# Two-layer trunk of gated feed-forward blocks and a two-branch mixer

A Trainium2 kernel in Tile, and a series of changes to it. Each change is traced through the code, then its result is given.

Each of the two layers runs an `ffn`, a `mixer` and a second `ffn` on a residual `h` that stays in SBUF. Weights stream through five `wraw` tiles (some half pieces of an `ffn` through the tags `y0` to `y3`), and `prep` splits each half piece into `whi` and `wlo`, which `take` hands out in the order of `plan` for three-product matmuls. Inside the mixer the string `ORDER` fixes the order of the units, and `_layout` packs the weight pieces in that same order. The `slots` tags have one slot each and are reused by successive tiles, `s2` has nine slots, and two PSUM pools give four `acc` and four `tr` banks. Data dependencies and slot releases order the engines; a unit that is split in two, such as a gate or `ssd`, keeps its tiles between its halves.

## The inputs

The reference program's inputs, by name, type and shape:

~~~text
x: float32 [1, 256, 1024]
ffn1_norm: float32 [2, 1024]
ffn1_w_in: float32 [2, 1024, 5632]
ffn1_w_out: float32 [2, 2816, 1024]
mix_norm: float32 [2, 1024]
w_in: float32 [2, 1024, 11312]
ssm_conv_w: float32 [2, 4, 3072]
ssm_conv_b: float32 [2, 3072]
ssm_dt_bias: float32 [2, 32]
ssm_a_log: float32 [2, 32]
ssm_d: float32 [2, 32]
ssm_norm: float32 [2, 2048]
ssm_w_branch: float32 [2, 2048, 1024]
dn_conv_w: float32 [2, 4, 3072]
dn_dt_bias: float32 [2, 8]
dn_a_log: float32 [2, 8]
dn_norm: float32 [2, 128]
dn_w_branch: float32 [2, 1024, 1024]
w_out: float32 [2, 1024, 1024]
ffn2_norm: float32 [2, 1024]
ffn2_w_in: float32 [2, 1024, 5632]
ffn2_w_out: float32 [2, 2816, 1024]
final_norm: float32 [1024]
~~~

## The kernel

This version passes the check below. Parts that the changes do not touch are left out, as marked.

~~~python
from contextlib import ExitStack
import concourse.bass as bass
import concourse.tile as tile
from concourse import mybir
from concourse._compat import with_exitstack
F32 = mybir.dt.float32
F32R = mybir.dt.float32r
I32 = mybir.dt.int32
AF = mybir.ActivationFunctionType
ALU = mybir.AluOpType
AX = mybir.AxisListType
PSUM = bass.MemoryType.PSUM
DRAM = bass.MemoryType.DRAM
P = 128
D = 1024
S = 256
DEPTH = 2
FF = 2816
EPS = 1e-6
KT = D // P
FC = FF // 256
GS = 4
LPW = 48 * 5 + 16 + 1
RPW = 112
CW = 7 * P
PRI = 400
NRAW = 5
NSPL = 5
START = 2
PLACES = 6 * [40]
TURN = (17, 19)
FFN = "f" + 8 * "c" + "A" + 4 * "c" + "A" + 4 * "c" + "A" + 2 * "c" + "A" + 2 * "c" + "BdBBBddddd"
PAIRS = [(1, 2), (3, 4), (5, 6), (7, 8)]
DIRECT = [0, 1, 18, 19, 20, 21]
ORDER = """
z20 s z10 z11 s z21 s M k1 k0 q1 k2 k3 K1 K0 q3 q0 K3 K2 v0 q2 I Q0 I Q3 I z30 v1 z31 Q2 v2 V0 I v3
V1 I V3 I Q1 V2 d0 R R R b3 R b2 b0 R b1 R d2 R x00 R d1 x01 R d3 R R P R g100 g101 D0 S0 x10 T0 D1
x11 g110 g111 S1 x20 T1 o x21 N D2 y S2 D3 x30 x31 T2 g000 g010 g001 S3 g011 T3
""".split()
@with_exitstack
def trunk_kernel(ctx, tc, x, wst, wsm, norms, lpar, rpar, cst, out):
    nc = tc.nc
    V, A, G, PE = nc.vector, nc.scalar, nc.gpsimd, nc.tensor
    cpool = ctx.enter_context(tc.tile_pool(name="cpool", bufs=1))
    wpool = ctx.enter_context(tc.tile_pool(name="wpool", bufs=1))
    slots = ctx.enter_context(tc.tile_pool(name="slots", bufs=1))
    s2 = ctx.enter_context(tc.tile_pool(name="s2", bufs=9))
    sm = ctx.enter_context(tc.tile_pool(name="sm", bufs=1))
    accp = ctx.enter_context(tc.tile_pool(name="accp", bufs=4, space=PSUM))
    trp = ctx.enter_context(tc.tile_pool(name="trp", bufs=4, space=PSUM))
    dram = ctx.enter_context(tc.tile_pool(name="dram", bufs=2, space=DRAM))
    def act(o, i, func=AF.Copy, **kw):
        return A.activation(out=o, in_=i, func=func, **kw)
    def tt(o, a, b, op):
        return V.tensor_tensor(out=o, in0=a, in1=b, op=op)
    def stt(o, a, s, b, op0, op1):
        return V.scalar_tensor_tensor(out=o, in0=a, scalar=s, in1=b, op0=op0, op1=op1)
    def ts(o, a, s1, op0, sc2=None, op1=None):
        if op1 is None:
            return V.tensor_scalar(out=o, in0=a, scalar1=s1, scalar2=None, op0=op0)
        return V.tensor_scalar(out=o, in0=a, scalar1=s1, scalar2=sc2, op0=op0, op1=op1)
    def f(ap):
        return ap.bitcast(F32)
    def tmp2(name):
        return s2.tile([P, 512], F32, tag="s2", name=name)
    def trb(name):
        return trp.tile([P, 512], F32, tag="tr", name=name)
    def accb(name):
        return accp.tile([P, 512], F32, tag="acc", name=name)
    def small(shape, name, bufs=2):
        return sm.tile(shape, F32, tag=name, name=name, bufs=bufs)
    n_dram = 2 * wst.shape[0]
    mix = (n_dram - 2 * DEPTH * (4 * FC + 22)) // DEPTH
    plan, stream = [], []
    def plan_plain(j, n):
        for i in range(j, j + n):
            stream.append(("w", i))
            plan.append(("d", [len(stream) - 1], len(stream)))
        return j + n
    def plan_ffn(j):
        o, j2, held = j + 4 * FC, j + 4 * FC + 22, []
        for kind in FFN:
            if kind in "fc":
                j = plan_plain(j, 4 if kind == "f" else 2)
            elif kind == "d":
                o = plan_plain(o, 1)
            elif kind == "A":
                y = len(stream)
                stream.extend([("y", o), ("w", o + 1), ("w", o + 2)])
                plan.append(("q0", (y, y, y + 1), y + 2))
                plan.append(("q1", (y, y + 1, y + 2), y + 3))
                plan.append(("q2", (y + 1, y, y + 2), y + 3))
                plan.append(("q3", (y, o + 3), y + 3))
                held.append((y, o + 2))
                o += 4
            else:
                y, b22 = held.pop(0)
                stream.append(("w", b22))
                plan.append(("q4", (len(stream) - 1,), len(stream)))
                stream.append(("w", b22 + 1))
                plan.append(("q5", (len(stream) - 1,), len(stream)))
                plan.append(("q6", (y,), len(stream)))
        return j2
    j0 = 0
    for _ in range(DEPTH):
        j0 = plan_ffn(plan_plain(plan_ffn(j0), mix))
    assert j0 == n_dram
    n_raw = len(stream)
    limit = []
    for _, _, need in plan:
        m, room = need, NRAW
        while m < n_raw:
            room -= stream[m][0] == "w"
            if not room:
                break
            m += 1
        limit.append(m)
    n_forms = len(plan)
    state = {"loaded": 0, "prepped": 0, "taken": 0, "last": None, "hold": False, "behind": {}, "late": {}, "first": 0, "turns": {}, "first_chunk": False, "cap": n_forms}
    raws, halves = {}, {}
    def tile_of(i):
        return wst[i // 2, :, (i % 2) * 1024 :][:, 0:1024]
    def add_to(r, i):
        G.dma_start(out=r[:], in_=tile_of(i), accum_op=ALU.add)
    def load(j):
        kind, i = stream[j][:2]
        if kind == "+":
            add_to(raws[stream[j][2]], i)
            return
        if kind == "y":
            r = slots.tile([P, 1024], F32, tag=f"y{state['first']}", name="wsum")
            state["first"] = (state["first"] + 1) % 4
        else:
            r = wpool.tile([P, 1024], F32, tag="wraw", name="wraw", bufs=NRAW)
        with ExitStack() as behind:
            if kind != "w":
                behind.enter_context(tc.issue_after(state["last"].ins))
            state["last"] = nc.sync.dma_start(r[:], tile_of(i))
        raws[j] = r
    def prep(i):
        kind, js, _ = plan[i]
        hi = wpool.tile([P, 1024], F32R, tag="whi", name="whi", bufs=NSPL)
        lo = wpool.tile([P, 1024], F32R, tag="wlo", name="wlo", bufs=NSPL)
        r = raws[js[0]]
        with ExitStack() as behind:
            for ins in state["behind"].pop(i, ()):
                behind.enter_context(tc.issue_after(ins))
            state["whi"] = act(hi[:], r[:])
            if kind in ("q1", "q2"):
                to, by = (raws[k][:] for k in js[1:])
                tt(to, to, by, ALU.add)
            if i in state["late"]:
                behind.enter_context(tc.issue_after(state["late"].pop(i).ins))
            tt(lo[:], r[:], f(hi[:]), ALU.subtract)
        if kind == "q0":
            tt(r[:], r[:], raws[js[2]][:], ALU.add)
        elif kind == "q3":
            add_to(r, js[1])
        for k in {"q0": (), "q1": (), "q2": js[::2], "q3": ()}.get(kind, (js[0],)):
            raws.pop(k)
        halves[i] = (hi, lo)
    def ahead(key, n, fn):
        while state[key] < n:
            fn(state[key])
            state[key] += 1
    def take():
        j = state["taken"]
        state["taken"] = j + 1
        ahead("loaded", limit[min(j + NSPL, n_forms) - 1], load)
        ahead("prepped", min(j + 1 if state["hold"] else j + NSPL, n_forms, state["cap"]), prep)
        return halves.pop(j)
    def rsqrt(o, v, shape):
        state["pow"] = G.tensor_tensor(out=o, in0=v, in1=mhalf[:, 0:1].to_broadcast(shape), op=ALU.pow)
    def norm_vec(i):
        nw = cpool.tile([P, D], F32, tag="nw", name="nw")
        with tc.issue_after(state["last"].ins):
            nc.sync.dma_start(nw[:], norms[i].partition_broadcast(P))
        return [nw[:, n * 512 : (n + 1) * 512] for n in range(2)]
    h = cpool.tile([P, 2, D], F32, name="h")
    cs = cpool.tile([P, CW], F32, name="cs")
    row = slots.tile([1, D], F32, tag="y0", name="row")
# ... lines 182 to 191 left out
    U = cs[:, P : 2 * P]
    UU = cs[:, P : 3 * P]
    LIMN = cs[:, 3 * P : 3 * P + 64]
    LIMT = cs[:, 3 * P + 64 : 4 * P]
    SEL = [cs[:, 4 * P : 5 * P], cs[:, 5 * P : 6 * P]]
    LAST = cs[:, 6 * P : 7 * P]
    mhalf = cpool.tile([P, 1], F32, name="mhalf")
    V.memset(mhalf[:], -0.5)
    one = cpool.tile([1, P], F32, name="one")
# ... lines 201 to 204 left out
    Y = [cpool.tile([P, 512], F32, name=f"Y{i}") for i in range(2)]
    for y in Y:
        G.memset(y[:], 0.0)
    uW = cpool.tile([P, KT * 2 * S + 64], F32R, name="uW")
    uT = uTh = uTl = None
    places = list(PLACES)
    def place_input():
        nonlocal uT, uTh, uTl
        o = places.pop(0)
        uT = uW[:, o : o + KT * 2 * S].rearrange("p (k o t) -> p k o t", k=KT, o=2)
        uTh, uTl = uT[:, :, 0], uT[:, :, 1]
    def rstd_of(t):
        ss = small([P, 2], "ss")
        for n in range(2):
            junk = tmp2("junk")
            state["square"] = act(junk[:], h[:, t, n * 512 : (n + 1) * 512], AF.Square, scale=1.0 / 32.0, accum_out=ss[:, n : n + 1])
        z = small([P, 2], "zz")
        ts(z[:, 0:1], ss[:, 0:1], ss[:, 1:2], ALU.add, EPS, ALU.add)
        rsqrt(z[:, 1:2], z[:, 0:1], [P, 1])
        return z[:, 1:2]
# ... lines 225 to 231 left out
        def turn(n):
            bank = trb("hnT")
            for k in range(4):
                PE.transpose(bank[:, k * P : (k + 1) * P], hns[n][:, k * P : (k + 1) * P], ident)
            oh = uTh[:, 4 * n : 4 * n + 4, t * P : (t + 1) * P]
            ol = uTl[:, 4 * n : 4 * n + 4, t * P : (t + 1) * P]
            bv = bank[:].rearrange("p (k t) -> p k t", k=4)
            return [act(oh, bv), tt(ol, bv, f(oh), ALU.subtract)]
# ... lines 240 to 279 left out
    def mm3(ps, lh, ll, rh, rl, start, stop):
        PE.matmul(ps, lh, rh, start=start, stop=False)
        PE.matmul(ps, lh, rl, start=False, stop=False)
        return PE.matmul(ps, ll, rh, start=False, stop=stop)
    def mm3w(ps, wh, wl, mh, ml, start, stop, cut=False):
        PE.matmul(ps, wh, mh, start=start, stop=False)
        if cut:
            PE.matmul(ps[:, :P], wh, ml[:, :P], start=False, stop=False)
            PE.matmul(ps[:, P:], wh, ml[:, P:], start=False, stop=False)
        else:
            PE.matmul(ps, wh, ml, start=False, stop=False)
        PE.matmul(ps, wl, mh, start=False, stop=stop)
# ... lines 292 to 360 left out
    def residual(po, nw):
        def add(t):
            banks = [(po[t][n][:], n * 512) for n in range(2)]
            if nw is None and t == 1:
                banks.append((po[2][:, 0:256], 768))
            for bank, c0 in banks:
                hv = h[:, t, c0 : c0 + bank.shape[-1]]
                ins = stt(hv, bank, 0.5, hv, ALU.mult, ALU.add)
            return ins
        if nw is None:
            return add
        norm_in(nw, add)
    def close(po, stat, n_k, nw):
        out_chunks(po, stat, list(range(2)), n_k - 1, group=2)
        out_chunks(po, stat, list(range(2, n_k - NSPL)), n_k - 1)
        state["hold"] = True
        out_chunks(po, stat, list(range(n_k - NSPL, n_k)), n_k - 1, group=NSPL, split=nw is None)
        return residual(po, nw)
    def block_products(todo, begin, end):
        for bank, st, prs in todo:
            wh, wl = take()
            for i, p in enumerate(prs):
                sh, sl = st(p)
                c = slice(i * 512, (i + 1) * 512)
                mm3(bank[:], sh, sl, wh[:, c], wl[:, c], begin and i == 0, end and i == 1)
# ... lines 386 to 388 left out
        def onto(o, u):
            G.dma_start(out=o, in_=u[:], accum_op=ALU.add)
# ... lines 391 to 401 left out
    def close_blocks(po, stat, sums, pb, nw):
# ... lines 403 to 419 left out
        if nw is None:
            po.append(trb("tail"))
        out_chunks(po, stat, direct, direct[-1], group=NSPL, split=nw is None, first=False)
        return residual(po, nw)
    def ffn(nxt):
        gh = [slots.tile([P, 8, S], F32R, tag=t_, name="gh") for t_ in ("sA", "sB", "sC")]
        gl = [slots.tile([P, 8, S], F32R, tag=t_, name="gl") for t_ in ("sD", "sE", "sF")]
        bsa = slots.tile([P, 2, 2, 3, P], F32R, tag="sG", name="bsa")
        bsb = slots.tile([P, 16, P], F32R, tag="sH", name="bsb")
        bsc = slots.tile([P, 4, 2, P], F32R, tag="sI", name="bsc")
        bsd = s2.tile([P, 2, 2, P], F32R, tag="s2", name="bsd")
        bsb3 = bsb[:, 0:12].rearrange("p (i o j) t -> p i o j t", i=2, o=2)
        bsb1 = bsb[:, 12:16].rearrange("p (i o) t -> p i o t", i=2)
        def sums(p, j):
            q, i = (p - 1) // 2, (p - 1) % 2
            if j < 3:
                b = (bsa[:], bsb3)[q % 2]
                return b[:, i, 0, j, :], b[:, i, 1, j, :]
            b = (bsc[:, 0:2], bsc[:, 2:4], bsb1, bsd[:])[q]
            return b[:, i, 0, :], b[:, i, 1, :]
# ... lines 440 to 455 left out
        def split(k0, bv):
            oh = gh[k0 // 8][:, k0 % 8 : k0 % 8 + 2, :]
            ol = gl[k0 // 8][:, k0 % 8 : k0 % 8 + 2, :]
            act(oh, bv)
            tt(ol, bv, f(oh), ALU.subtract)
        def stat(k, t):
            return (gh[k // 8][:, k % 8, t * P : (t + 1) * P], gl[k // 8][:, k % 8, t * P : (t + 1) * P])
# ... lines 463 to 471 left out
        for c in range(FC - 1):
            g2 = tmp2("g2")
            for a in range(2):
# ... lines 475 to 477 left out
                sg = s2.tile([P, S], F32, tag="ca", name="sg", bufs=2)
# ... lines 479 to 504 left out
    def mixer(l, nxt):
        with tc.issue_after(state["last"].ins):
            wsr = slots.tile([P, KT, 48], F32, tag="y3", name="wsr")
            nc.sync.dma_start(wsr[:], wsm[l])
            rp = cpool.tile([P, RPW], F32, tag="rp", name="rp")
            nc.sync.dma_start(rp[:], rpar[l].partition_broadcast(P))
            lp = cpool.tile([P, LPW], F32, tag="lp", name="lp")
# ... lines 512 to 519 left out
        def tok_unit(key, part, done):
            if part != 1:
                open_[key] = [accb("t0"), accb("t1")]
            tok_chunk(open_[key], range(KT) if part is None else range(4 * part, 4 * part + 4))
            if part != 0:
                for t in range(2):
                    done(t, open_[key][t])
        def z_unit(g, part):
            if part != 1:
                yz[g] = slots.tile([P, 2, 512], F32, tag=f"y{g}", name="yz")
            tok_unit(("z", g), part, lambda t, ps: act(yz[g][:, t, :], ps[:], AF.Silu))
        def conv(ps, ti, dest, bias):
            cp = lp[:, 5 * ti : 5 * ti + 5]
            ca = s2.tile([P, S], F32, tag="ca", name="ca", bufs=2)
            if bias:
                act(ca[:], ps, AF.Identity, scale=cp[:, 3:4], bias=cp[:, 4:5])
            else:
                act(ca[:], ps, AF.Copy, scale=cp[:, 3:4])
            for j in range(1, 4):
                stt(ca[:, j:], ps[:, : S - j], cp[:, 3 - j : 4 - j], ca[:, j:], ALU.mult, ALU.add)
            act(dest, ca[:].rearrange("p (c i) -> p c i", c=4), AF.Silu)
        z_unit(0, None)
        wsc = cpool.tile([P, KT, 2, 48], F32R, tag="wsc", name="wsc")
# ... lines 543 to 550 left out
        rows = sm.tile([40, 2, P], F32, tag="rows", name="rows", bufs=1)
        rdram = dram.tile([40, S], F32, tag="rdram", name="rdram")
        gbt = []
        def scalars():
# ... lines 555 to 562 left out
            smT = s2.tile([96, S], F32, tag="s2", name="smT")
# ... lines 564 to 572 left out
            scr = s2.tile([P, 5, 2, 40], F32, tag="s2", name="scr")
            xb, ax, z, s_, q_ = (scr[:, i] for i in range(5))
            tt(xb, pv[:, :, 0:40], rp[:, None, 0:40].to_broadcast([P, 2, 40]), ALU.add)
            act(dq[:, :, 8:16], pv[:, :, 40:48], AF.Tanh, scale=0.5)
# ... lines 577 to 579 left out
            with tc.issue_after(act(z, ax, AF.Exp, scale=-1.0).ins):
                act(ea[:], alog, AF.Exp)
            ts(s_, z, 2.0, ALU.add)
            V.reciprocal(out=s_, in_=s_)
            tt(s_, s_, z, ALU.mult)
            tt(q_, s_, s_, ALU.mult)
            ts(z, q_, 1.0 / 15.0, ALU.mult)
            for d_ in (13.0, 11.0, 9.0, 7.0, 5.0, 3.0):
                stt(z, z, 1.0 / d_, q_, ALU.add, ALU.mult)
            stt(z, z, 1.0, s_, ALU.add, ALU.mult)
            ts(ax, xb, 0.0, ALU.max)
            stt(sp[:], z, 2.0, ax, ALU.mult, ALU.add)
# ... lines 592 to 616 left out
        kP = slots.tile([P, 4, 4, 2, 64], F32, tag="sA", name="kP")
        qP = slots.tile([P, 4, 4, 2, 64], F32, tag="sB", name="qP")
        Q = slots.tile([P, 16, P], F32, tag="sC", name="Q")
        AT = slots.tile([P, 16, P], F32, tag="sD", name="AT")
        T = slots.tile([P, 16, P], F32, tag="sE", name="T")
        TT = slots.tile([P, 16, P], F32, tag="sF", name="TT")
# ... lines 623 to 625 left out
        dT = slots.tile([P, 16, 64], F32, tag="sI", name="dT")
        dN = slots.tile([P, 16, 64], F32, tag="y3", name="dN")
        kd = slots.tile([P, 3, 4, P], F32, tag="sG", name="kd")
        vb = slots.tile([P, 4, 4, P], F32, tag="sH", name="vb")
# ... lines 630 to 637 left out
        def masks():
            for hp in range(4):
                gb = s2.tile([P, 2, 4, 64], F32, tag="s2", name="gb")
# ... lines 641 to 667 left out
        def turned(src, hp):
            bank = trb("turned")
            for c in range(4):
                PE.transpose(bank[:, c * P : (c + 1) * P], src[:, hp, c].rearrange("p a i -> p (a i)"), ident)
            nb = small([P, 4], "nb")
            junk = tmp2("x2")
            for c in range(4):
                sl = slice(c * P, (c + 1) * P)
                act(junk[:, sl], bank[:, sl], AF.Square, accum_out=nb[:, c : c + 1])
            return bank, nb
        def own(bank, x, y, hp):
            for c in range(4):
                for a in range(2):
                    PE.matmul(
                        bank[64 * a : 64 * a + 64, c * 64 : (c + 1) * 64], x[:, hp, c, a, :], y[:, hp, c, a, :],
                        start=True, stop=True,
                    )
        qev = {}
        def k_unit(hp):
# ... lines 687 to 690 left out
            def rest():
# ... lines 692 to 699 left out
                kk = s2.tile([P, 4, 64], F32, tag="s2", name="kk")
# ... lines 701 to 716 left out
            def rest():
                _, nb = turned(qP, hp)
                ts(oe[:, hp], nb[:], EPS, ALU.add, EPS * 128.0, ALU.mult)
                qkb = trb("qkb")
                own(qkb, kP, qP, hp)
                for a in range(2):
                    rows_ = slice(64 * a, 64 * a + 64)
                    qk = qkb[rows_, 0:256].rearrange("p (c i) -> p c i", c=4)
                    tt(AT[rows_, 4 * hp : 4 * hp + 4, rows_], dT[rows_, 4 * hp : 4 * hp + 4], qk, ALU.mult)
                yield
            return rest()
        def v_unit(hp):
            ps = accb("vv")
            chan_chunk(ps, hp == 2)
            vP = s2.tile([P, 4, 2, 64], F32, tag="s2", name="vP")
            for a in range(2):
                conv(ps[:, a * S : (a + 1) * S], 16 + 2 * hp + a, vP[:, :, a, :], False)
            def rest():
                vtb = trb("vtb")
                for c in range(4):
                    PE.transpose(vtb[:, c * P : (c + 1) * P], vP[:, c].rearrange("p a i -> p (a i)"), ident)
                for c in range(4):
                    act(vb[:, c, hp, :], vtb[:, c * P : (c + 1) * P], scale=c2[:, hp, c : c + 1])
                yield
            return rest()
        def invert():
            dq1 = dram.tile([P, 16, 16], F32, tag="dq1", name="dq1")
            dq2 = dram.tile([P, 2, 16, 16], F32, tag="dq2", name="dq2")
# ... lines 745 to 747 left out
            X = s2.tile([P, 16, 16], F32, tag="s2", name="X")
            X2 = s2.tile([P, 2, 16, 16], F32, tag="s2", name="X2")
# ... lines 750 to 768 left out
            def half_mm(bank, i, lhsT, rhs, w=64):
                for r in (0, 64):
                    PE.matmul(bank[r : r + 64, i * w : (i + 1) * w], lhsT[:, r : r + 64], rhs, start=True, stop=True)
# ... lines 772 to 820 left out
        def recur():
            St = slots.tile([P, 2, 4, P], F32, tag="sI", name="St")
# ... lines 823 to 878 left out
                so = small([P, 4], "so")
                V.tensor_reduce(out=so[:], in_=o2[:].rearrange("p (h d) -> p h d", h=4), axis=AX.X, op=ALU.add)
                stt(so[:], so[:], 1.0 / 128.0, oe[:, :, c], ALU.mult, ALU.add)
                rsqrt(so4[:, c], so[:], [P, 4])
                yield
                tt(vb[:, c], vb[:, c], so4[:, c, :, None].to_broadcast([P, 4, P]), ALU.mult)
        def drain(g):
            for _ in g:
                pass
        def zd_unit(hp):
            ps = accb("zd")
            chan_chunk(ps)
            act(late["zdT"][:, 2 * hp : 2 * hp + 2, :].rearrange("p h t -> p (h t)"), ps[:], AF.Silu)
        def bc_unit(i, dst):
            ps = accb("bc")
            chan_chunk(ps)
            for a in range(2):
                conv(ps[:, a * S : (a + 1) * S], 24 + 2 * i + a, dst[:, 2 * i + a].rearrange("p (c i) -> p c i", c=4), True)
        late = {}
        def bcm(i):
            if "BC" not in late:
                late["BC"] = slots.tile([P, 8, S], F32, tag="sC", name="BC")
            bc_unit(i, late["BC"])
        def zdm(i):
            if "zdT" not in late:
                late["zdT"] = slots.tile([P, 8, S], F32, tag="sE", name="zdT")
            zd_unit(i)
        def ssd_pre():
            BT, CT = late["BC"][:, 0:4], late["BC"][:, 4:8]
            cbt = slots.tile([P, 3 * GS, P], F32, tag="sF", name="cbt")
            late["cbx"] = cbx = cbt[:, 2 * GS :]
            late["cbm"] = cbm = cbt[:, : 2 * GS].rearrange("p (g t) l -> p g t l", g=GS)
            for g in range(GS):
                cbb = trb("cbb")
                PE.matmul(cbb[:, 0 : 2 * P], BT[:, g, 0:P], CT[:, g, :], start=True, stop=True)
                PE.matmul(cbb[:, 2 * P : 3 * P], BT[:, g, P : 2 * P], CT[:, g, P : 2 * P], start=True, stop=True)
                tt(
                    cbm[:, g],
                    cbb[:].rearrange("p (t o l) -> p t o l", t=2, o=2)[:, :, 0, :],
                    U[:, None, :].to_broadcast([P, 2, P]),
                    ALU.mult,
                )
                act(cbx[:, g], cbb[:, P : 2 * P])
            yield
        xsT = {}
        decs = {}
        def decay(g):
            dc = slots.tile([P, 8, 2, P], F32, tag=("sA", "sB")[g % 2], name="dc")
            nc.sync.dma_start(
                dc[:].rearrange("p h t l -> p (h t l)"),
                rdram[8 * g : 8 * g + 8].rearrange("a b -> (a b)").partition_broadcast(P),
            )
            tt(
                dc[:], dc[:],
                ac[:, :, 8 * g : 8 * g + 8].rearrange("p t h -> p h t")[:, :, :, None].to_broadcast([P, 8, 2, P]),
                ALU.subtract,
            )
            dv = dc[:].rearrange("p h t l -> p (h t l)")
            ts(dv, dv, 0.0, ALU.min)
            act(dv, dv, AF.Exp)
            tt(dc[:], dc[:], late["cbm"][:, g, None].to_broadcast([P, 8, 2, P]), ALU.mult)
            decs[g] = dc
        def xs_unit(g, i):
            if i == 0:
                xsT[g] = slots.tile([P, 4, S], F32, tag=("sG", "sI")[g % 2], name="xsT")
            ps = accb("xs")
            chan_chunk(ps, (g, i) == (2, 0))
            for a in range(2):
                conv(
                    ps[:, a * S : (a + 1) * S], 32 + 4 * g + 2 * i + a,
                    xsT[g][:, 2 * i + a].rearrange("p (c i) -> p c i", c=4), True,
                )
        def ssd(g):
            dc = decs[g]
            hs = slice(8 * g, 8 * g + 8)
            def bc8(ap):
                return ap[:, :, None].to_broadcast([P, 8, 64])
            def v8(ap):
                return ap.rearrange("p (h d) -> p h d", h=8)
            xd, xt = [], []
            for t in range(2):
                xb_ = trb("xsb")
                for k in range(4):
                    PE.transpose(xb_[:, k * P : (k + 1) * P], xsT[g][:, k, t * P : (t + 1) * P], ident)
                d1 = tmp2("xD")
                d2 = tmp2("xdt")
                tt(v8(d1[:]), v8(xb_[:]), bc8(dsk[:, hs]), ALU.mult)
                tt(v8(d2[:]), v8(xb_[:]), bc8(sp[:, t, hs]), ALU.mult)
                xd.append(d1)
                xt.append(d2)
            xe = tmp2("xe")
            tt(v8(xe[:]), v8(xt[0][:]), bc8(dE[:, hs]), ALU.mult)
            yield
            for t in range(2):
                yb = trb("ydb")
                for hh in range(8):
                    for r in (0, 64):
                        PE.matmul(
                            yb[r : r + 64, hh * 64 : (hh + 1) * 64], dc[:, hh, t, r : r + 64],
                            xt[t][:, hh * 64 : (hh + 1) * 64], start=True, stop=True,
                        )
                tt(xd[t][:], xd[t][:], yb[:], ALU.add)
            yob = trb("yob")
            PE.matmul(yob[:], late["cbx"][:, g, :], xe[:], start=True, stop=True)
            yo = tmp2("yo")
            tt(v8(yo[:]), v8(yob[:]), bc8(eA[:, hs]), ALU.mult)
            tt(xd[1][:], xd[1][:], yo[:], ALU.add)
            ss = small([P, 2], "sss")
            for t in range(2):
                yv = yz[g][:, t, :]
                tt(yv, yv, xd[t][:], ALU.mult)
                jk = tmp2("jk")
                act(jk[:], yv, AF.Square, accum_out=ss[:, t : t + 1])
            ts(ss[:], ss[:], 1.0 / 512.0, ALU.mult, EPS, ALU.add)
            rr = small([P, 2], "srr")
            rsqrt(rr[:], ss[:], [P, 2])
            for t in range(2):
                yv = yz[g][:, t, :]
                act(yv, yv, scale=rr[:, t : t + 1])
            yield
        tg = {}
        def gate(s_, n, part):
            if s_ not in tg:
                tg[s_] = slots.tile([P, 2, D], F32, tag=("sA", "sD")[s_], name="tg")
            v = tg[s_][:, :, n * 512 : (n + 1) * 512]
            tok_unit(("g", s_, n), part, lambda t, ps: act(v[:, t, :], ps[:], AF.Tanh, scale=0.5))
        brT = {}
        def dn_T(hp):
            bank = trb("oT")
            bv = bank[:].rearrange("p (a c i) -> p a c i", a=2, c=4)
            for c in range(4):
                PE.transpose(bv[:, :, c, :], vb[:, c, hp, :], ident)
            og = tmp2("og")
            stt(og[:], bank[:], dnw, late["zdT"][:, 2 * hp : 2 * hp + 2, :].rearrange("p h t -> p (h t)"), ALU.mult, ALU.mult)
            oh = s2.tile([P, 2, S], F32R, tag="s2", name="bh")
            ol = s2.tile([P, 2, S], F32R, tag="s2", name="bl")
            act(oh[:].rearrange("p a t -> p (a t)"), og[:])
            tt(ol[:].rearrange("p a t -> p (a t)"), og[:], f(oh[:]).rearrange("p a t -> p (a t)"), ALU.subtract)
            brT[("d", hp)] = (oh, ol)
        def ss_T(j):
            bank = trb("yT")
            g, k0 = j // 2, (j % 2) * 2
            for k in range(2):
                for t in range(2):
                    c0 = (k0 + k) * P
                    PE.transpose(bank[:, k * S + t * P : k * S + (t + 1) * P], yz[g][:, t, c0 : c0 + P], ident)
            oh = s2.tile([P, 2, S], F32R, tag="s2", name="bh")
            ol = s2.tile([P, 2, S], F32R, tag="s2", name="bl")
            for k in range(2):
                w = snw[:, 2 * j + k : 2 * j + k + 1]
                act(oh[:, k], bank[:, k * S : (k + 1) * S], scale=w)
                stt(ol[:, k], bank[:, k * S : (k + 1) * S], w, f(oh[:, k]), ALU.mult, ALU.subtract)
            brT[("s", j)] = (oh, ol)
        def branch(kind, n, mk, tail=1):
            ps = [[accb("b"), accb("b")] for _ in range(2)]
            held = {}
            def stat(k, t):
                oh, ol = held[k // 2]
                return oh[:, k % 2, t * P : (t + 1) * P], ol[:, k % 2, t * P : (t + 1) * P]
            made = 1
            for j0 in list(range(n - tail)) + [n - tail]:
                js = range(j0, j0 + (tail if j0 == n - tail else 1))
                while made < min(js[-1] + 2, n):
                    mk(made)
                    made += 1
                for j in js:
                    held[j] = brT.pop((kind, j))
                out_chunks(ps, stat, [2 * j + i for j in js for i in range(2)], 2 * n - 1, group=2 * len(js))
            return ps
        def dn_branch():
            ps = branch("d", 4, dn_T)
            m = tg[1]
            for t in range(2):
                for n in range(2):
                    sl = slice(n * 512, (n + 1) * 512)
                    stt(m[:, t, sl], m[:, t, sl], 1.0, ps[t][n][:], ALU.add, ALU.mult)
        sc, inv, rc = scalars(), invert(), recur()
        units = {"k": k_unit, "q": q_unit, "v": v_unit}
        rests, heads = {}, {}
        def step(name):
            kind, arg = name[0], name[1:]
            num = [int(c) for c in arg if c.isdigit()]
            if kind == "z":
                z_unit(num[0], num[1])
            elif kind in "kqv":
                rests[name] = units[kind](*num)
            elif kind in "KQV":
                drain(rests[name.lower()])
            elif kind == "s":
                next(sc, None)
            elif kind == "M":
                masks()
            elif kind == "I":
                next(inv, None)
            elif kind == "R":
                next(rc, None)
            elif kind == "b":
                bcm(*num)
            elif kind == "d":
                zdm(*num)
            elif kind == "x":
                xs_unit(*num)
            elif kind == "P":
                drain(ssd_pre())
            elif kind == "D":
                decay(*num)
            elif kind == "g":
                gate(*num)
            elif kind == "S":
                heads[num[0]] = ssd(*num)
                next(heads[num[0]])
            elif kind == "T":
                drain(heads[num[0]])
            elif kind == "o":
                dn_T(0)
            elif kind == "y":
                ss_T(0)
            elif kind == "N":
                dn_branch()
        for name in ORDER:
            step(name)
        m = tg[1]
        ps = branch("s", 8, ss_T)
        mh = slots.tile([P, KT, S], F32R, tag="sE", name="mh")
        ml = slots.tile([P, KT, S], F32R, tag="sH", name="ml")
        def merge(t):
            for n in range(2):
                sl = slice(n * 512, (n + 1) * 512)
                mt = tmp2("mt")
                stt(mt[:], tg[0][:, t, sl], 1.0, ps[t][n][:], ALU.add, ALU.mult)
                tt(m[:, t, sl], m[:, t, sl], mt[:], ALU.add)
                bank = trb("mT")
                for k in range(4):
                    PE.transpose(bank[:, k * P : (k + 1) * P], m[:, t, n * 512 + k * P : n * 512 + (k + 1) * P], ident)
                oh = mh[:, 4 * n : 4 * n + 4, t * P : (t + 1) * P]
                ol = ml[:, 4 * n : 4 * n + 4, t * P : (t + 1) * P]
                bv = bank[:].rearrange("p (k t) -> p k t", k=4)
                act(oh, bv)
                tt(ol, bv, f(oh), ALU.subtract)
        for t in range(2):
            with tc.high_priority(offset=PRI):
                merge(t)
        po = [[accb("o"), accb("o")] for _ in range(2)]
        def stat(k, t):
            return mh[:, k, t * P : (t + 1) * P], ml[:, k, t * P : (t + 1) * P]
        close(po, stat, 8, nxt)
    norm_first(nw0)
    for l in range(DEPTH):
        ffn(norm_vec(3 * l + 1))
        mixer(l, 3 * l + 2)
        add = ffn(norm_vec(3 * l + 3) if l + 1 < DEPTH else None)
    nw = norm_vec(3 * DEPTH)
    for t in range(2):
        add(t)
        cuts = ((0, 512), (512, 1024)) if t == 0 else ((0, 512), (512, 768), (768, 1024))
        ss = small([P, 4], "ssf", 1) if t else small([P, 2], "ss")
        o = tmp2("fo"), tmp2("fo")
        for i, (c0, c1) in enumerate(cuts):
            junk = tmp2("junk")
            act(junk[:, : c1 - c0], h[:, t, c0:c1], AF.Square, scale=1.0 / 32.0, accum_out=ss[:, i : i + 1])
            n = c0 // 512
            tt(o[n][:, c0 - 512 * n : c1 - 512 * n], h[:, t, c0:c1], nw[n][:, c0 - 512 * n : c1 - 512 * n], ALU.mult)
            if i == 1 and t:
                tt(ss[:, 3:4], ss[:, 0:1], ss[:, 1:2], ALU.add)
        z = small([P, 2], "zz")
        ts(z[:, 0:1], ss[:, i : i + 1], ss[:, 3:4] if t else ss[:, 0:1], ALU.add, EPS, ALU.add)
        rsqrt(z[:, 1:2], z[:, 0:1], [P, 1])
        ts(o[0][:], o[0][:], z[:, 1:2], ALU.mult)
        act(o[1][:], o[1][:], scale=z[:, 1:2])
        nc.sync.dma_start(out[t * P : (t + 1) * P, 0:512], o[0][:])
        (nc.scalar if t else nc.sync).dma_start(out[t * P : (t + 1) * P, 512:1024], o[1][:])
def _layout(inp):
    import numpy as np
    f32 = np.float32
    def cols(w):
        n = w.shape[1] // 512
        a = w.reshape(2, 4, P, n, 512)
        return a.transpose(3, 0, 2, 1, 4).reshape(2 * n, P, 2048)
    def chans(w):
        n = w.shape[1] // 256
        return w.reshape(8, P, n, 256).transpose(2, 1, 0, 3).reshape(n, P, 2048)
    def rows(w):
        n = w.shape[0] // 256
        return w.reshape(n, 2, P, 1024).transpose(0, 2, 1, 3).reshape(n, P, 2048)
    def blocks(w):
        a = w.reshape(2 * FC, P, 2, 512)
        out, direct, prs = [], list(DIRECT), list(PAIRS)
        for kind in FFN:
            if kind == "d":
                out.append(a[direct.pop(0)].reshape(P, 1024))
            elif kind == "A":
                two = prs.pop(0)
                for r, c in ((0, 0), (0, 1), (1, 1), (1, 0)):
                    out.append(np.concatenate([a[2 * p + r, :, c] for p in two], axis=1))
        return np.stack(out).reshape(FC, 2, P, 1024).transpose(0, 2, 1, 3).reshape(FC, P, 2048)
    wst, wsm, lpar, rpar, norms = [], [], [], [], []
    for l in range(DEPTH):
        def ffn(wi, wo):
            gate, up = wi[:, :FF], wi[:, FF:]
            wst.append(cols(np.concatenate([gate[:, :256], up[:, :256]], axis=1)))
            both = np.stack([gate[:, 256:].reshape(D, -1, P), up[:, 256:].reshape(D, -1, P)], axis=2)
            wst.append(chans(both.reshape(D, -1)))
            wst.append(blocks(wo))
        ffn(inp["ffn1_w_in"][l], inp["ffn1_w_out"][l])
        w = inp["w_in"][l]
        o = 0
        parts = []
        for s in (2048, 3072, 32, 3072, 1024, 8, 8, 1024, 1024):
            parts.append(w[:, o : o + s])
            o += s
        z_s, xbc, dt_s, qkv, z_d, b_d, a_d, g_s, g_d = parts
        zs, kc, qc, vc = cols(z_s), chans(qkv[:, 1024:2048]), chans(qkv[:, :1024]), chans(qkv[:, 2048:])
        xc, zd, gs, gd = chans(xbc[:, :2048]), chans(z_d), cols(g_s), cols(g_d)
        pieces = {"N": rows(inp["dn_w_branch"][l])}
        pieces.update({f"z{g}{i}": zs[2 * g + i : 2 * g + i + 1] for g in range(GS) for i in range(2)})
        for key, w, n in (("k", kc, 4), ("q", qc, 4), ("v", vc, 4), ("d", zd, 4), ("b", chans(xbc[:, 2048:]), 4)):
            pieces.update({f"{key}{i}": w[i : i + 1] for i in range(n)})
        pieces.update({f"x{g}{i}": xc[2 * g + i : 2 * g + i + 1] for g in range(GS) for i in range(2)})
        for s, w in enumerate((gs, gd)):
            pieces.update({f"g{s}{n}{i}": w[2 * n + i : 2 * n + i + 1] for n in range(2) for i in range(2)})
        wst += [zs[:2]] + [pieces[name] for name in ORDER if name in pieces]
        wst.append(rows(inp["ssm_w_branch"][l]))
        wst.append(rows(inp["w_out"][l]))
        ffn(inp["ffn2_w_in"][l], inp["ffn2_w_out"][l])
        wsm.append(np.concatenate([dt_s, a_d, b_d], axis=1).reshape(KT, P, 48).transpose(1, 0, 2))
        cw = np.zeros((48, P, 5), f32)
        dc = inp["dn_conv_w"][l]
        sc = inp["ssm_conv_w"][l]
        sb = inp["ssm_conv_b"][l]
        order = [(dc, 1024, 8, None), (dc, 0, 8, None), (dc, 2048, 8, None), (sc, 2048, 8, sb), (sc, 0, 16, sb)]
        i = 0
        for cwt, c0, n, bias in order:
            for j in range(n):
                sl = slice(c0 + j * P, c0 + (j + 1) * P)
                cw[i, :, :4] = cwt[:, sl].T
                if bias is not None:
                    cw[i, :, 4] = bias[sl]
                i += 1
        lpar.append(
            np.concatenate(
                [cw.transpose(1, 0, 2).reshape(P, 240), inp["ssm_norm"][l].reshape(16, P).T, inp["dn_norm"][l].reshape(P, 1)],
                axis=1,
            )
        )
        rpar.append(
            np.concatenate(
# ... lines 1225 to 1230 left out
    U = (i[:, None] <= i[None, :]).astype(f32)
# ... lines 1232 to 1248 left out
def kernel(**inputs):
# ... lines 1250 to 1255 left out
    for name in ("x", "wst", "wsm", "norms", "lpar", "rpar", "cst"):
        a = np.ascontiguousarray(laid[name])
        arrays[f"in_{name}_dram"] = a
        args.append(nc.dram_tensor(f"in_{name}_dram", a.shape, mybir.dt.from_np(a.dtype), kind="ExternalInput").ap())
    args.append(nc.dram_tensor("out_dram", (S, D), F32, kind="ExternalOutput").ap())
# ... lines 1261 to 1265 left out
~~~

## The check

Each version is built for the chip and then run in the instruction-level simulator with its race detector on. The run must end, and the outputs must be finite and agree with the reference within bounds. A version can fail by a data race (a PSUM bank conflict among them), a semaphore race, a deadlock, NaN or inf, wrong values, a read of memory that it has not written, or a refusal by the build. The simulator fills memory that was never written with NaN and refuses most reads of bytes that still belong to an earlier tile. Tile gives a tile its slot at its first write; tiles of one tag take their slots in the order in which the code first writes them, while other ready work may be reordered; a deadlock over slots is found when the kernel is built.

## Change 1, to the kernel above

~~~diff
--- before.py
+++ after.py
@@ -34,8 +34,8 @@
 DIRECT = [0, 1, 18, 19, 20, 21]
 ORDER = """
 z20 s z10 z11 s z21 s M k1 k0 q1 k2 k3 K1 K0 q3 q0 K3 K2 v0 q2 I Q0 I Q3 I z30 v1 z31 Q2 v2 V0 I v3
-V1 I V3 I Q1 V2 d0 R R R b3 R b2 b0 R b1 R d2 R x00 R d1 x01 R d3 R R P R g100 g101 D0 S0 x10 T0 D1
-x11 g110 g111 S1 x20 T1 o x21 N D2 y S2 D3 x30 x31 T2 g000 g010 g001 S3 g011 T3
+V1 I V3 I Q1 V2 d0 R R R b3 R b2 b0 R b1 R d2 R x00 R d1 x01 R d3 R R P R g100 D0 g101 S0 x10 T0 D1
+g110 x11 g111 S1 g000 x20 g001 T1 D2 o x21 N y S2 x30 D3 g010 T2 x31 g011
 """.split()
 @with_exitstack
 def trunk_kernel(ctx, tc, x, wst, wsm, norms, lpar, rpar, cst, out):
@@ -999,7 +999,7 @@
         tg = {}
         def gate(s_, n, part):
             if s_ not in tg:
-                tg[s_] = slots.tile([P, 2, D], F32, tag=("sA", "sD")[s_], name="tg")
+                tg[s_] = slots.tile([P, 2, D], F32, tag=("sC", "sD")[s_], name="tg")
             v = tg[s_][:, :, n * 512 : (n + 1) * 512]
             tok_unit(("g", s_, n), part, lambda t, ps: act(v[:, t, :], ps[:], AF.Tanh, scale=0.5))
         brT = {}
@@ -1029,7 +1029,7 @@
                 act(oh[:, k], bank[:, k * S : (k + 1) * S], scale=w)
                 stt(ol[:, k], bank[:, k * S : (k + 1) * S], w, f(oh[:, k]), ALU.mult, ALU.subtract)
             brT[("s", j)] = (oh, ol)
-        def branch(kind, n, mk, tail=1):
+        def branch(kind, n, mk, tail=1, between={}):
             ps = [[accb("b"), accb("b")] for _ in range(2)]
             held = {}
             def stat(k, t):
@@ -1038,6 +1038,8 @@
             made = 1
             for j0 in list(range(n - tail)) + [n - tail]:
                 js = range(j0, j0 + (tail if j0 == n - tail else 1))
+                if j0 in between:
+                    step(between[j0])
                 while made < min(js[-1] + 2, n):
                     mk(made)
                     made += 1
~~~

The change reorders the tail of `ORDER`, dropping `S3` and `T3` from it, moves `tg[0]` from `sA` to `sC`, and gives `branch` a `between` dictionary whose steps its loop runs. Two things are to be checked: whether the last read of `BC` in `sC` comes before `g000` first writes `tg[0]`, and whether `ssd(3)` runs to its end before `ss_T(6)` reads `yz[3]`.

`late["BC"]` is filled by the `b` units and read only in `ssd_pre`, through `BT` and `CT`. Its products go to `cbt` in `sF`, and later steps read `late["cbm"]` and `late["cbx"]`. In the new `ORDER`, `P` stands before `g000`. `g000` passes part 0, which never calls `done`, so the first write of `tg[0]` is the `act` of `g001`. It takes `sC` once the eight matmuls of `P` have released `BC`, and the first place holds.

`ssd` is started only by an `S` step and resumed only by a `T` step. The new `ORDER` has these for groups 0, 1 and 2 and none for group 3. Both callers, `branch("d", 4, dn_T)` and `branch("s", 8, ss_T)`, leave `between` at `{}`, so `if j0 in between:` is false on every pass and `ssd(3)` never runs.

`yz[3]` therefore keeps the plain `AF.Silu` result of `z30` and `z31`, without the product by `xd` or the scale `rr`. `ss_T(6)` and `ss_T(7)` transpose it, and 512 of 2048 channels enter the branch product wrong but finite.

Verdict: it gives wrong values.

Result: the version gave wrong values.

~~~text
output 0 (1, 256, 1024): relative error 5.201e-01 (under 2e-2 is asked for); farthest at (0, 0, 67): 18.2075252532959 for -7.059502601623535
~~~

## Change 2, to the kernel above

~~~diff
--- before.py
+++ after.py
@@ -999,7 +999,7 @@
         tg = {}
         def gate(s_, n, part):
             if s_ not in tg:
-                tg[s_] = slots.tile([P, 2, D], F32, tag=("sA", "sD")[s_], name="tg")
+                tg[s_] = slots.tile([P, 2, D], F32, tag=("sC", "sD")[s_], name="tg")
             v = tg[s_][:, :, n * 512 : (n + 1) * 512]
             tok_unit(("g", s_, n), part, lambda t, ps: act(v[:, t, :], ps[:], AF.Tanh, scale=0.5))
         brT = {}
@@ -1029,7 +1029,7 @@
                 act(oh[:, k], bank[:, k * S : (k + 1) * S], scale=w)
                 stt(ol[:, k], bank[:, k * S : (k + 1) * S], w, f(oh[:, k]), ALU.mult, ALU.subtract)
             brT[("s", j)] = (oh, ol)
-        def branch(kind, n, mk, tail=1):
+        def branch(kind, n, mk, tail=1, between={}):
             ps = [[accb("b"), accb("b")] for _ in range(2)]
             held = {}
             def stat(k, t):
@@ -1038,6 +1038,8 @@
             made = 1
             for j0 in list(range(n - tail)) + [n - tail]:
                 js = range(j0, j0 + (tail if j0 == n - tail else 1))
+                if j0 in between:
+                    step(between[j0])
                 while made < min(js[-1] + 2, n):
                     mk(made)
                     made += 1
@@ -1098,7 +1100,7 @@
         for name in ORDER:
             step(name)
         m = tg[1]
-        ps = branch("s", 8, ss_T)
+        ps = branch("s", 8, ss_T, between={1: "S3", 3: "T3"})
         mh = slots.tile([P, KT, S], F32R, tag="sE", name="mh")
         ml = slots.tile([P, KT, S], F32R, tag="sH", name="ml")
         def merge(t):
~~~

The change moves `tg[0]` to `sC`, lets `branch` run steps named in a `between` dictionary, and passes `S3` and `T3` there for the `"s"` branch, with `ORDER` as before. Two things are to be checked: whether `yz[3]` is gated and normalised by `ssd(3)` exactly once per layer, and whether `s2` has slots for all tiles live inside `branch`.

`ORDER` still contains `S3` and ends with `T3`, so `ssd(3)` has already multiplied `yz[3]` by `xd` and scaled it by `rr` when the `"s"` branch starts. The `"s"` call then runs `step("S3")` at `j0` 1, where `heads[num[0]] = ssd(*num)` makes a fresh generator, and `step("T3")` at `j0` 3. `xsT[3]` in `sI` and `decs[3]` in `sB` have no successor before that, so the second run computes the same `xd`.

`tt(yv, yv, xd[t][:], ALU.mult)` thus acts on a tile that is already gated, and a second normalisation follows. `ss_T(6)` is made at `j0` 5, after both runs. Up to a row scale, `yz[3]` holds the silu times `xd` squared instead of `xd`; the sign of `xd` is lost in a quarter of the channels.

In `s2`, `S3` leaves two `xD`, two `xdt` and `xe`. With the `bh`/`bl` pairs 1 and 2 that fills nine slots. Pair 3 takes the slots of pair 1 once chunks 2 and 3 have read it, so nothing blocks, and the fault shows only as wrong values in every layer.

Verdict: it gives wrong values.

Result: the version gave wrong values.

~~~text
output 0 (1, 256, 1024): relative error 3.089e-01 (under 2e-2 is asked for); farthest at (0, 128, 700): -1.8764972686767578 for 13.147032737731934
~~~

## Change 3, to the kernel above

This one passes the check and is taken as given; some later changes start from it.

~~~diff
--- before.py
+++ after.py
@@ -1029,7 +1029,7 @@
                 act(oh[:, k], bank[:, k * S : (k + 1) * S], scale=w)
                 stt(ol[:, k], bank[:, k * S : (k + 1) * S], w, f(oh[:, k]), ALU.mult, ALU.subtract)
             brT[("s", j)] = (oh, ol)
-        def branch(kind, n, mk, tail=1):
+        def branch(kind, n, mk, tail=1, between={}):
             ps = [[accb("b"), accb("b")] for _ in range(2)]
             held = {}
             def stat(k, t):
@@ -1098,7 +1098,7 @@
         for name in ORDER:
             step(name)
         m = tg[1]
-        ps = branch("s", 8, ss_T)
+        ps = branch("s", 8, ss_T, between={1: "S3", 3: "T3"})
         mh = slots.tile([P, KT, S], F32R, tag="sE", name="mh")
         ml = slots.tile([P, KT, S], F32R, tag="sH", name="ml")
         def merge(t):
~~~

## Change 4, to the kernel above

~~~diff
--- before.py
+++ after.py
@@ -999,7 +999,7 @@
         tg = {}
         def gate(s_, n, part):
             if s_ not in tg:
-                tg[s_] = slots.tile([P, 2, D], F32, tag=("sA", "sD")[s_], name="tg")
+                tg[s_] = slots.tile([P, 2, D], F32, tag=("sC", "sD")[s_], name="tg")
             v = tg[s_][:, :, n * 512 : (n + 1) * 512]
             tok_unit(("g", s_, n), part, lambda t, ps: act(v[:, t, :], ps[:], AF.Tanh, scale=0.5))
         brT = {}
~~~

The change moves the gate tile `tg[0]` from the tag `sA` to the tag `sC`. Two things are to be checked: whether `ssd_pre` has made the last read of `BC` in `sC` before `g000` first writes `tg[0]`, and whether `tg[0]` is released by `merge` before the next `ffn` first writes its `gh` tile in `sC`.

`late["BC"]` takes `sC` when the `b` units write it, and its only readers are the matmuls of `ssd_pre`, two for each of `GS` = 4 groups. Their results go through `cbb` banks to `cbt`, tag `sF`; `decay` then reads `late["cbm"]` and `ssd` reads `late["cbx"]`. `P` precedes `g000` in `ORDER`. `g000` and `g010` are part 0 and write only `acc` banks, so `tg[0]` is first written by the `act` in `done` at `g001`. By its place in the order of `sC` it gets the slot when those eight matmuls have released `BC`. None of them waits for a gate, so the wait ends.

`tg[0]` is written by `g001` and `g011` and read by `stt(mt[:], tg[0][:, t, sl], ...)` in `merge`, four times over `t` and `n`. `merge` needs the banks `ps`, `tg[1]`, `s2` and `tr` tiles and the outputs `mh` and `ml` in `sE` and `sH`, none of which lies in `sC`. The following `ffn` call writes its third `gh` tile in `sC` through `split`, after `mixer` in code order, so that write waits for the four reads and no read waits for it.

Verdict: it passes the check.

Result: the version passed the check.

## Change 5, on top of change 3

~~~diff
--- before.py
+++ after.py
@@ -34,8 +34,8 @@
 DIRECT = [0, 1, 18, 19, 20, 21]
 ORDER = """
 z20 s z10 z11 s z21 s M k1 k0 q1 k2 k3 K1 K0 q3 q0 K3 K2 v0 q2 I Q0 I Q3 I z30 v1 z31 Q2 v2 V0 I v3
-V1 I V3 I Q1 V2 d0 R R R b3 R b2 b0 R b1 R d2 R x00 R d1 x01 R d3 R R P R g100 g101 D0 S0 x10 T0 D1
-x11 g110 g111 S1 x20 T1 o x21 N D2 y S2 D3 x30 x31 T2 g000 g010 g001 S3 g011 T3
+V1 I V3 I Q1 V2 d0 R R R b3 R b2 b0 R b1 R d2 R x00 R d1 x01 R d3 R R P R g100 D0 g101 S0 x10 T0 D1
+g000 x11 g110 S1 x20 g111 T1 D2 o g010 x21 N y S2 x30 D3 g001 T2 x31 g011
 """.split()
 @with_exitstack
 def trunk_kernel(ctx, tc, x, wst, wsm, norms, lpar, rpar, cst, out):
@@ -999,7 +999,7 @@
         tg = {}
         def gate(s_, n, part):
             if s_ not in tg:
-                tg[s_] = slots.tile([P, 2, D], F32, tag=("sA", "sD")[s_], name="tg")
+                tg[s_] = slots.tile([P, 2, D], F32, tag=("sC", "sD")[s_], name="tg")
             v = tg[s_][:, :, n * 512 : (n + 1) * 512]
             tok_unit(("g", s_, n), part, lambda t, ps: act(v[:, t, :], ps[:], AF.Tanh, scale=0.5))
         brT = {}
@@ -1038,6 +1038,8 @@
             made = 1
             for j0 in list(range(n - tail)) + [n - tail]:
                 js = range(j0, j0 + (tail if j0 == n - tail else 1))
+                if j0 in between:
+                    step(between[j0])
                 while made < min(js[-1] + 2, n):
                     mk(made)
                     made += 1
~~~

The change reorders the tail of `ORDER`, spreading the gate halves among other units, moves `tg[0]` to `sC`, and makes `branch` run `S3` and `T3` from `between`. Two things are to be checked: whether `ssd(3)` finishes `yz[3]` before `ss_T(6)` reads it, and whether the four `acc` banks suffice for every unit placed between a gate's two halves.

The `"s"` call passes `between={1: "S3", 3: "T3"}`, as in the version it starts from. With `n` 8 and `tail` 1, each iteration `j0` below 7 makes `ss_T(j0 + 1)`. `ss_T(6)` is made at `j0` 5, after `T3` has drained `ssd(3)` at `j0` 3, so the first place holds.

`accp` has four banks, and part 0 of a gate takes two that only `done` in part 1 frees. At `x20`, `g000` and `g110` hold all four, but the two weight halves of `g111` follow the two of `x20` and fit in five `whi` slots, so `g111` can free its pair. At `x21`, `g000` and `g010` hold all four, and its `xs` bank waits for `g001` or `g011`.

Between `g010` and `g001` the stream has two halves for `x21`, eight for `N` and two for `x30`. `x21` holds two `whi` slots and the first three halves of `N` hold the rest. `N` needs four `b` banks, behind `xs`, so it consumes none. The halves of `g001` are never prepared, its `done` never frees a bank, and `x21` never starts: a deadlock.

Verdict: it deadlocks.

Result: the version deadlocked.

~~~text
DeadlockException: Deadlock detected!
Tile xs_5579 (needed by I-5592, InstMatmult from kernel.py::285) is waiting for a slot of tag 'acc' of pool 'accp' (bufs=4); all of that tag's slots are held by t0_5189, t0_5541, t1_5190, t1_5542.
Tile whi_5588 (needed by I-5590, InstActivation from kernel.py::53) is waiting for a slot of tag 'whi' (without tag= or offset=, a tile's tag is its name) of pool 'wpool' (bufs=5); all of that tag's slots are held by whi_5435, whi_5441, whi_5545, whi_5551, whi_5582.
Tile wraw_5667 (needed by I-5668, InstDMACopy from kernel.py::138) is waiting for a slot of tag 'wraw' (without tag= or offset=, a tile's tag is its name) of pool 'wpool' (bufs=5); all of that tag's slots are held by wraw_5439, wraw_5543, wraw_5549, wraw_5580, wraw_5586.
[cut]
~~~

## Change 6, on top of change 3

~~~diff
--- before.py
+++ after.py
@@ -34,8 +34,8 @@
 DIRECT = [0, 1, 18, 19, 20, 21]
 ORDER = """
 z20 s z10 z11 s z21 s M k1 k0 q1 k2 k3 K1 K0 q3 q0 K3 K2 v0 q2 I Q0 I Q3 I z30 v1 z31 Q2 v2 V0 I v3
-V1 I V3 I Q1 V2 d0 R R R b3 R b2 b0 R b1 R d2 R x00 R d1 x01 R d3 R R P R g100 g101 D0 S0 x10 T0 D1
-x11 g110 g111 S1 x20 T1 o x21 N D2 y S2 D3 x30 x31 T2 g000 g010 g001 S3 g011 T3
+V1 I V3 I Q1 V2 d0 R R R b3 R b2 b0 R b1 R d2 R x00 R d1 x01 R d3 R R P R g100 D0 g101 S0 x10 T0 D1
+g110 x11 g111 S1 g000 x20 g001 T1 D2 o x21 N y S2 x30 D3 g010 T2 x31 g011
 """.split()
 @with_exitstack
 def trunk_kernel(ctx, tc, x, wst, wsm, norms, lpar, rpar, cst, out):
@@ -999,7 +999,7 @@
         tg = {}
         def gate(s_, n, part):
             if s_ not in tg:
-                tg[s_] = slots.tile([P, 2, D], F32, tag=("sA", "sD")[s_], name="tg")
+                tg[s_] = slots.tile([P, 2, D], F32, tag=("sC", "sD")[s_], name="tg")
             v = tg[s_][:, :, n * 512 : (n + 1) * 512]
             tok_unit(("g", s_, n), part, lambda t, ps: act(v[:, t, :], ps[:], AF.Tanh, scale=0.5))
         brT = {}
@@ -1038,6 +1038,8 @@
             made = 1
             for j0 in list(range(n - tail)) + [n - tail]:
                 js = range(j0, j0 + (tail if j0 == n - tail else 1))
+                if j0 in between:
+                    step(between[j0])
                 while made < min(js[-1] + 2, n):
                     mk(made)
                     made += 1
~~~

The change reorders the tail of `ORDER`, bringing gates forward, moves `tg[0]` to `sC`, and makes `branch` run `S3` and `T3` from `between` instead of from `ORDER`. Two things are to be checked: whether the `acc` and `s2` slots suffice for the tiles held across interleaved units, and whether `T3` finishes `yz[3]` before `ss_T(6)` reads it.

In `accp` a gate holds two of four banks from part 0 to part 1. Between `g100` and `g101` stands only `D0`, which takes no bank. Between `g110` and `g111` stands `x11`, between `g000` and `g001` stands `x20`, and between `g010` and `g011` stand `T2`, which takes no `acc` bank, and `x31`; each `x` unit has one `xs` bank: three at most. At `N` and at the `"s"` branch, which take four `b` banks, no gate is open.

In `s2`, an `S` step leaves five tiles until its `T`. The units between them use the tag `ca` or none. Around `S2` the pair of `y` makes seven, leaving two for `yo` and `jk`. In the `"s"` loop, chunks 0 and 1 release pair 0 before `S3`; pairs 1 and 2 with its five tiles make nine, and pair 3 follows when chunks 2 and 3 release pair 1. `T3` frees `xt` and `xe` by matmuls that need no further `s2` slot.

`between` is passed by the version it starts from, so `S3` and `T3`, now absent from `ORDER`, run once, at `j0` 1 and 3. `ss_T(6)` is made at `j0` 5 and reads the finished `yz[3]`. `tg[0]` is first written at `g001`, after `P` has made the last reads of `BC` in `sC`.

Verdict: it passes the check.

Result: the version passed the check.

## Change 7, on top of change 6

~~~diff
--- before.py
+++ after.py
@@ -999,7 +999,7 @@
         tg = {}
         def gate(s_, n, part):
             if s_ not in tg:
-                tg[s_] = slots.tile([P, 2, D], F32, tag=("sC", "sD")[s_], name="tg")
+                tg[s_] = slots.tile([P, 2, D], F32, tag=("sA", "sD")[s_], name="tg")
             v = tg[s_][:, :, n * 512 : (n + 1) * 512]
             tok_unit(("g", s_, n), part, lambda t, ps: act(v[:, t, :], ps[:], AF.Tanh, scale=0.5))
         brT = {}
~~~

The change moves the gate tile `tg[0]` from `sC` back to `sA`, keeping the reordered `ORDER` and the steps run from `between`. Two things are to be checked: whether `T0` finishes reading `decs[0]` before `g000` first writes `tg[0]` in `sA`, and whether `tg[0]` can be released without waiting on work that needs the `dc` tile of `D2`.

`decs[0]` is the `dc` tile that `D0` places in `sA`; its last readers are the `ydb` matmuls in the second half of `ssd(0)`, which `T0` drains. `T0` stands before `g000`. `g000` is part 0 and writes only banks, so `tg[0]` is first written by the `act` of `g001`, after those matmuls have released `sA`. The first place holds.

`slots` has `bufs=1`, so `sA` is one slot. `ORDER` has `g000 x20 g001 T1 D2`, hence `tg[0]` owns `sA` when `D2` asks for it: `decay(2)` picks `("sA", "sB")[g % 2]`, which is `sA`. The DMA that fills this `dc` waits for `tg[0]` to be released.

The last reads of `tg[0]` are in `merge`, which also reads the four banks `ps` of the `"s"` branch. That branch needs `ss_T(4)` and `ss_T(5)`, which read `yz[2]` after `T2` has gated it. `T2` multiplies with `decs[2]`, the very `dc` tile that waits. `D2` waits for `merge`, `merge` for `T2`, and `T2` for `D2`, so the build finds a deadlock on `sA`.

Verdict: it deadlocks.

Result: the version deadlocked.

~~~text
DeadlockException: Deadlock detected!
Tile dc_5562 (needed by I-5563, InstDMACopy from kernel.py::927) is waiting for a slot of tag 'sA' of pool 'slots' (bufs=1); all of that tag's slots are held by tg_5357.
Tile whi_6240 (needed by I-6242, InstActivation from kernel.py::53) is waiting for a slot of tag 'whi' (without tag= or offset=, a tile's tag is its name) of pool 'wpool' (bufs=5); all of that tag's slots are held by whi_6114, whi_6120, whi_6167, whi_6173, whi_6234.
Tile wraw_6279 (needed by I-6280, InstDMACopy from kernel.py::138) is waiting for a slot of tag 'wraw' (without tag= or offset=, a tile's tag is its name) of pool 'wpool' (bufs=5); all of that tag's slots are held by wraw_6118, wraw_6165, wraw_6171, wraw_6232, wraw_6238.
[cut]
~~~
